# A change to a kernel

A Trainium2 kernel in Tile for eight cores. Each change is traced through the code before it is run; then its result is given, and at the end why.

## The inputs

From the reference program:

~~~python
D_MODEL = 1024
BATCH = 1
SEQ = 2048
DEPTH = 1
MIX_WIDTH = D_MODEL
RWKV_WIDTH = MIX_WIDTH // 2
POOL_WIDTH = MIX_WIDTH - RWKV_WIDTH
HEAD_DIM = 64
RWKV_HEADS = RWKV_WIDTH // HEAD_DIM
DECAY_LORA = 64
AAA_LORA = 64
GATE_LORA = 128
POOL_WINDOWS = (2, 4, 8, 16)
POOL_GROUPS = len(POOL_WINDOWS)
POOL_GROUP_DIM = POOL_WIDTH // POOL_GROUPS
RWKV_COLS = 3 * RWKV_WIDTH + DECAY_LORA + AAA_LORA + GATE_LORA
IN_COLS = RWKV_COLS + POOL_WIDTH
RWKV_SPLITS = (RWKV_WIDTH, 2 * RWKV_WIDTH, 3 * RWKV_WIDTH,
               3 * RWKV_WIDTH + DECAY_LORA, 3 * RWKV_WIDTH + DECAY_LORA + AAA_LORA)
D_FF = 2816
CONV_WIDTH = 3
NORM_EPS = 1e-6
GN_EPS = 64e-5
kernel_name = 'hymba_rwkv7_pool_convffn'
_drawn_inputs = setup_float32
def setup_float32(seed: int = 0) -> dict:
    key = jax.random.key(0)
    ks = jax.random.split(key, 24)
    n = lambda k, s: jax.random.normal(k, s, jnp.float32)
    L = DEPTH
    return {
        'x': n(ks[0], (BATCH, SEQ, D_MODEL)),
        'pre_mix_norm': 1.0 + 0.05 * n(ks[1], (L, D_MODEL)),
        'w_in': n(ks[2], (L, D_MODEL, IN_COLS)) * D_MODEL ** -0.5,
        'mu_shift': jax.random.uniform(ks[3], (L, RWKV_COLS), jnp.float32),
        'w0': -1.0 + 0.5 * n(ks[4], (L, RWKV_WIDTH)),
        'w_decay_up': n(ks[5], (L, DECAY_LORA, RWKV_WIDTH)) * 0.5 * DECAY_LORA ** -0.5,
        'a0': 0.1 * n(ks[6], (L, RWKV_WIDTH)),
        'w_aaa_up': n(ks[7], (L, AAA_LORA, RWKV_WIDTH)) * 0.5 * AAA_LORA ** -0.5,
        'w_gate_up': n(ks[8], (L, GATE_LORA, RWKV_WIDTH)) * GATE_LORA ** -0.5,
        'k_k': 0.85 + 0.05 * n(ks[9], (L, RWKV_WIDTH)),
        'k_a': 1.0 + 0.05 * n(ks[10], (L, RWKV_WIDTH)),
        'r_k': 0.1 * n(ks[11], (L, RWKV_HEADS, HEAD_DIM)),
        'ln_x_w': 1.0 + 0.05 * n(ks[12], (L, RWKV_WIDTH)),
        'ln_x_b': 0.01 * n(ks[13], (L, RWKV_WIDTH)),
        'w_pool': n(ks[14], (L, POOL_GROUPS, POOL_GROUP_DIM, POOL_GROUP_DIM)) * POOL_GROUP_DIM ** -0.5,
        'pool_scale': 1.0 + 0.05 * n(ks[15], (L, POOL_WIDTH)),
        'w_out': n(ks[16], (L, MIX_WIDTH, D_MODEL)) * MIX_WIDTH ** -0.5,
        'post_mix_norm': 1.0 + 0.05 * n(ks[17], (L, D_MODEL)),
        'pre_ffn_norm': 1.0 + 0.05 * n(ks[18], (L, D_MODEL)),
        'w_up': n(ks[19], (L, D_MODEL, 2 * D_FF)) * D_MODEL ** -0.5,
        'conv_w': n(ks[20], (L, CONV_WIDTH, 2 * D_FF)) * CONV_WIDTH ** -0.5,
        'conv_b': 0.01 * n(ks[21], (L, 2 * D_FF)),
        'w_down': n(ks[22], (L, D_FF, D_MODEL)) * D_FF ** -0.5,
        'post_ffn_norm': 1.0 + 0.05 * n(ks[23], (L, D_MODEL)),
    }
def setup_float32(seed=0):
    import zlib
    import numpy as np
    out = dict(_drawn_inputs(seed))
    spreads = {}
    factors = {'k_k': 8.0, 'ln_x_b': 8.0, 'conv_b': 6.668}
    for name, (base, spread) in spreads.items():
        noise = np.random.default_rng([zlib.crc32(name.encode()), seed]).standard_normal(out[name].shape)
        drawn = base * np.exp(spread * noise) if base else spread * noise
        out[name] = jnp.asarray(drawn.astype(out[name].dtype))
    for name, factor in factors.items():
        out[name] = (out[name] * factor).astype(out[name].dtype)
    return out
def setup_inputs():
    return {k: jnp.asarray(v).astype(jnp.bfloat16) for k, v in setup_float32(0).items()}
~~~

## The kernel

This version passes the check below. Parts that the changes do not touch are left out, as marked.

~~~python
import math
import ml_dtypes
import numpy as np
from contextlib import ExitStack
import concourse.bass as bass
from concourse import mybir
BF = mybir.dt.bfloat16
F32 = mybir.dt.float32
I32 = mybir.dt.int32
AF = mybir.ActivationFunctionType
OP = mybir.AluOpType
AX = mybir.AxisListType
GROUPS = [list(range(8))]
DECAY_C = math.exp(-0.5)
WINDOWS = (2, 4, 8, 16)
def input_shard_spec():
    return {}
def _constants():
    p = np.arange(128)[:, None]
    f = np.arange(128)[None, :]
    s = p % 64
    t64 = np.arange(64)[None, :]
    cols = {}
    cols["ident"] = (p == f)
    cols["tri"] = (p // 64 == f // 64) & (p <= f)
    cols["tris"] = (p // 64 == f // 64) & (p < f)
    cols["blkc"] = (p // 64 == np.arange(2)[None, :])
    cols["one"] = (p >= 0) & (f >= 0)
    cols["i64"] = (s == t64)
    cols["cen"] = 1.0 * (p == f) - (p // 64 == f // 64) / 64.0
    cols["ma"] = (s < t64)
    cols["mr"] = (s <= t64)
    cols["l0"] = (s // 2 == t64 // 2) & (s <= t64)
    for i in range(1, 6):
        m = 1 << i
        cols["n%d" % i] = ((s // (2 * m) == t64 // (2 * m)) & (s % (2 * m) >= m) & (t64 % (2 * m) < m)) | (s == t64)
    for g, w in enumerate(WINDOWS):
        cols["band%d" % g] = 1.0 * ((p <= f) & (p > f - w)) - w * (p == f)
        t16 = np.arange(16)[None, :]
        cols["prev%d" % g] = (p - 128 > t16 - w)
        cols["halo%d" % g] = (p < 16) & (p - 16 > t16 - w)
    off, parts, at = {}, [], 0
    for k, v in cols.items():
        v = np.broadcast_to(np.asarray(v, dtype=np.float32), (128, v.shape[1]))
        off[k] = (at, at + v.shape[1])
        at += v.shape[1]
        parts.append(v)
    cb = np.concatenate(parts, axis=1).astype(ml_dtypes.bfloat16)
    tab = np.zeros((8, 128, 80), np.float32)
    for c in range(8):
        for g, w in enumerate(WINDOWS):
            cnt = np.minimum(256 * c + np.arange(16) + 1, w)
# ... lines 53 to 56 left out
    for c in range(8):
        for g, w in enumerate(WINDOWS):
            cnt = np.minimum(256 * c + np.arange(128) + 1, w)
            band0[c, :, g, :] = 1.0 * ((p <= f) & (p > f - w)) - cnt[None, :] * (p == f)
    return cb, off, tab.reshape(1024, 80), band0.reshape(1024, 512).astype(ml_dtypes.bfloat16)
def kernel(tc, ins, outs):
    nc = tc.nc
    V, A, G, PE = nc.vector, nc.scalar, nc.gpsimd, nc.tensor
    mm = PE.matmul
# ... lines 66 to 68 left out
    band_d = nc.inline_tensor(band_np)
    pid_s = nc.sync.partition_id()
    pid_v = nc.vector.partition_id()
    x_d = ins["x"]
    top = ExitStack()
    cst = top.enter_context(tc.sbuf_pool(name="cst", bufs=1))
    wbig = top.enter_context(tc.sbuf_pool(name="wbig", bufs=1))
    sA = ExitStack()
    tA = sA.enter_context(tc.sbuf_pool(name="tA", bufs=1))
    sW = ExitStack()
    t1 = sW.enter_context(tc.sbuf_pool(name="win", bufs=1, side="right"))
    ps = top.enter_context(tc.psum_pool(name="ps", bufs=4))
    ph = top.enter_context(tc.psum_pool(name="ph", bufs=4))
    def bank(shape, dt=F32):
        return ps.tile(shape, dt, name="bk", tag="bk")
    def hold(shape, dt=F32):
        return ph.tile(shape, dt, name="hd", tag="hd")
    vd = cst.tile([128, 48], F32, name="vd")
    V.memset(vd[:, 32:33], -0.5)
    wz = t1.tile([128, 512], BF, name="wz")
    V.memset(wz[:], 0.0)
    pw = ph.tile([128, 512], F32, name="hd", tag="hd")
    hn = t1.tile([128, 3, 1024], BF, name="hn")
    scr = t1.tile([128, 2, 1024], BF, name="scr")
    xh = t1.tile([16, 1024], BF, name="xh")
    xt = cst.tile([128, 2, 1024], BF, name="xt")
    cb = cst.tile([128, cb_np.shape[1]], BF, name="cb")
    tab = cst.tile([128, 80], F32, name="tab")
    nc.sync.dma_start(out=xt[:, 0, :], in_=x_d[0, bass.ds(pid_s * 256, 128), :])
    nc.sync.dma_start(out=xt[:, 1, :], in_=x_d[0, bass.ds(pid_s * 256 + 128, 128), :])
    nc.sync.dma_start(out=xh[:], in_=x_d[0, bass.ds((pid_s * 256 + 2032) % 2048, 16), :])
    nc.scalar.dma_start(out=cb[:, 0:128], in_=cb_d[:, 0:128])
    def C(k):
        return cb[:, off[k][0]:off[k][1]]
    ident = C("ident")
    place = [("pre_mix_norm", 8), ("mu_shift", 14), ("a0", 4), ("k_k", 4), ("k_a", 4), ("r_k", 4), ("pool_scale", 4),
             ("pre_ffn_norm", 8)]
    nv = sum(n for _, n in place)
    vec = t1.tile([nv, 128], BF, name="vec")
    vo, at = {}, 0
    for i, (k, n) in enumerate(place):
        vo[k] = at
        ap = ins[k]
        ap = ap[:, :].rearrange("o (r c) -> (o r) c", c=128) if k != "r_k" else ap[0, :, :].rearrange("(r h) c -> r (h c)", h=2)
        (nc.gpsimd if i % 2 else nc.scalar).dma_start(out=vec[at:at + n, :], in_=ap)
        at += n
    A.activation(vd[:, 40:41], vd[:, 32:33], AF.Exp)
    nc.sync.dma_start(out=tab[:], in_=tab_d[bass.ds(pid_s * 128, 128), :])
    wi = ins["w_in"]
    wt = {}
    def load_in(k, c0, n, pool):
        wt[k] = pool.tile([128, 8, n], BF, name="win_" + k)
        nc.sync.dma_start(out=wt[k][:], in_=wi[0, :, c0:c0 + n].rearrange("(k p) f -> p k f", p=128))
    wd = t1.tile([128, 512], BF, name="wd")
    w0t = t1.tile([1, 512], BF, name="w0t")
    load_in("l", 1536, 256, t1)
    nc.scalar.dma_start(out=cb[:, 128:], in_=cb_d[:, 128:])
    nc.gpsimd.dma_start(out=wd[0:64, :], in_=ins["w_decay_up"][0, :, :])
    nc.gpsimd.dma_start(out=wd[64:128, :], in_=ins["w_aaa_up"][0, :, :])
    nc.gpsimd.dma_start(out=w0t[:], in_=ins["w0"][:, :])
    load_in("k", 512, 512, t1)
    load_in("v", 1024, 512, t1)
    load_in("r", 0, 512, tA)
    load_in("p", 1792, 512, tA)
    wg = cst.tile([128, 512], BF, name="wg")
    wpl = cst.tile([128, 4, 128], BF, name="wpl")
    rows = cst.tile([128, 2, 512], BF, name="rows")
    grow = cst.tile([128, 2, 1024], BF, name="grow")
    band0 = tA.tile([128, 4, 128], BF, name="band0")
    nc.sync.dma_start(out=wg[:], in_=ins["w_gate_up"][0, :, :])
    nc.sync.dma_start(out=wpl[:], in_=ins["w_pool"][0, :, :, :].rearrange("g c d -> c g d"))
    nc.sync.dma_start(out=band0[:].rearrange("p g t -> p (g t)"), in_=band_d[bass.ds(pid_s * 128, 128), :])
    for i, k in enumerate(("ln_x_w", "ln_x_b")):
        nc.sync.dma_start(out=rows[:, i, :], in_=ins[k][:, :].broadcast_to([128, 512]))
    wo = wbig.tile([128, 8, 1024], BF, name="wo")
    nc.sync.dma_start(out=wo[:], in_=ins["w_out"][0, :, :].rearrange("(k p) f -> p k f", p=128))
    for i, k in enumerate(("post_mix_norm", "post_ffn_norm")):
        nc.sync.dma_start(out=grow[:, i, :], in_=ins[k][:, :].broadcast_to([128, 1024]))
    cvec = cst.tile([88, 2, 128], BF, name="cvec")
    for i, src in enumerate((ins["conv_w"][0, 2, :], ins["conv_w"][0, 1, :], ins["conv_w"][0, 0, :], ins["conv_b"][0, :])):
        nc.sync.dma_start(out=cvec[44 * (i % 2):44 * (i % 2) + 44, i // 2, :], in_=src.rearrange("(r c) -> r c", c=128))
    wu = []
    def load_up(i, dst):
        pair = []
        for half in range(2):
            t = dst(half)
            c0 = half * 2816 + 256 * i
            nc.sync.dma_start(out=t, in_=ins["w_up"][0, :, c0:c0 + 256].rearrange("(k p) f -> p k f", p=128))
            pair.append(t)
        wu.append(pair)
    wuA = wbig.tile([128, 4, 8, 256], BF, name="wuA")
    NPRE = 5
    for i in range(NPRE):
        if i < 2:
            load_up(i, lambda half: wuA[:, 2 * i + half, :, :])
        else:
            load_up(i, lambda half: wbig.tile([128, 8, 256], BF, name="wu%d_%d" % (i, half))[:])
    vc = cst.tile([128, nv], F32, name="vc")
    cvc = cst.tile([128, 2, 88], F32, name="cvc")
    omu, ha0, cka, hka = vd[:, 0:14], vd[:, 16:20], vd[:, 20:24], vd[:, 24:28]
    def col(k, i=0):
        return vc[:, vo[k] + i:vo[k] + i + 1]
    def rsqrt(out, x, n, pool, between=()):
        ti = pool.tile([128, n], I32, name="rs_i", bufs=2)
        t = pool.tile([128, n], F32, name="rs_t", bufs=2)
        y = pool.tile([128, n], F32, name="rs_y", bufs=2)
        V.tensor_scalar(ti[:], x.bitcast(I32), 1, None, OP.logical_shift_right)
        between = list(between)
        V.tensor_scalar(ti[:], ti[:], -1.0, float(0x5f3759df), OP.mult, OP.add)
        cur = ti[:].bitcast(F32)
        for last in (False, True):
            V.tensor_tensor(t[:], cur, cur, OP.mult)
            if between:
                between.pop(0)()
            V.scalar_tensor_tensor(t[:], t[:], -0.5, x, OP.mult, OP.mult)
            if between:
                between.pop(0)()
            V.scalar_tensor_tensor(out if last else y[:], t[:], 1.5, cur, OP.add, OP.mult)
            cur = y[:]
    st = cst.tile([128, 3, 4], F32, name="st")
    hT = tA.tile([128, 8, 272], BF, name="hT")
    ALL = {mybir.EngineType.PE, mybir.EngineType.Activation, mybir.EngineType.DVE, mybir.EngineType.Pool}
    order = ExitStack()
    order.enter_context(tc.manual_schedule(engines=ALL))
    def warm(n):
        for _ in range(n):
            mm(pw[:], lhsT=wz[:, 0:128], rhs=wz[:], start=True, stop=True)
    def sumsq(eng, src, n, dst, k):
        if eng is A:
            A.activation(scr[:n, 0, 0:k], src, AF.Square, accum_out=dst)
        else:
            V.scalar_tensor_tensor(scr[:n, 1, 0:k], src, 1.0, src, OP.mult, OP.mult, accum_out=dst)
    warm(10)
    pt = bank([128, nv], BF)
    PE.transpose(pt[:], vec[:], ident[:nv, :nv])
    warm(5)
# ... lines 205 to 211 left out
    for t in range(3):
        n = 128 if t < 2 else 16
        G.tensor_scalar(st[:n, t, 2:3], st[:n, t, 0:1], st[:n, t, 1:2], 1024e-6, OP.add, OP.add)
        G.tensor_tensor(st[:n, t, 3:4], st[:n, t, 2:3], vd[:n, 32:33], OP.pow)
    G.tensor_tensor(st[:16, 2, 3:4], st[:16, 2, 3:4], tab[:16, 64:65], OP.mult)
    for t in range(2):
        V.tensor_scalar(hn[:, t, :], xt[:, t, :], st[:, t, 3:4], 32.0, OP.mult, OP.mult)
    for t in range(2):
        for kq in range(2):
            pt = bank([128, 4, 128], BF)
            for k4 in range(4):
                PE.transpose(pt[:, k4, :], hn[:, t, 512 * kq + 128 * k4:512 * kq + 128 * k4 + 128], ident)
            o = hT[:, 4 * kq:4 * kq + 4, 16 + 128 * t:144 + 128 * t]
            nd = 4 - 4 * kq + 2 * kq * t
            if nd:
                V.tensor_tensor(o[:, 0:nd, :], pt[:, 0:nd, :], gcol[:, 4 * kq:4 * kq + nd].unsqueeze(2).broadcast_to([128, nd, 128]), OP.mult)
            for k4 in range(nd, 4):
                A.mul(o[:, k4, :], pt[:, k4, :], gcol[:, 4 * kq + k4:4 * kq + k4 + 1])
        warm(2)
        if t == 0:
            V.tensor_scalar(hn[:16, 2, :], xh[:], st[:16, 2, 3:4], 32.0, OP.mult, OP.mult)
    pt = bank([128, 8, 16], BF)
    for k in range(8):
        PE.transpose(pt[:, k, :], hn[:16, 2, 128 * k:128 * k + 128], ident[:16, :16])
    warm(2)
    V.tensor_tensor(hT[:, :, 0:16], pt[:], gcol.unsqueeze(2).broadcast_to([128, 8, 16]), OP.mult)
    V.tensor_scalar(omu, vc[:, vo["mu_shift"]:vo["mu_shift"] + 14], -1.0, 1.0, OP.mult, OP.add)
    V.tensor_scalar(ha0, vc[:, vo["a0"]:vo["a0"] + 4], 0.5, None, OP.mult)
    turn = [0]
    def proj(w, c, lo):
        turn[0] += 1
        pt = (hold if turn[0] % 2 else bank)([128, 272 - lo])
        for k in range(8):
            mm(pt[:], lhsT=w[:, k, 128 * c:128 * c + 128], rhs=hT[:, k, lo:272], start=(k == 0), stop=(k == 7))
        return pt
    def mix(pt, mi, out, pool=tA):
        tmp = pool.tile([128, 256], F32, name="mixt", bufs=3)
        A.mul(tmp[:], pt[:, 1:257], omu[:, mi:mi + 1])
        V.scalar_tensor_tensor(out, pt[:, 0:256], col("mu_shift", mi), tmp[:], OP.mult, OP.add)
    lo32 = t1.tile([128, 2, 256], F32, name="lo32")
    lora = t1.tile([128, 256], BF, name="lora")
    sg = tA.tile([128, 256], BF, name="sg")
    kb = t1.tile([128, 4, 256], BF, name="kb")
    kk = t1.tile([128, 4, 256], BF, name="kk")
    sq = t1.tile([128, 4, 256], BF, name="sq")
    lwb = t1.tile([128, 2, 512], BF, name="lwb")
    al = t1.tile([128, 4, 256], BF, name="al")
    eL = tA.tile([128, 4, 256], BF, name="eL")
    eM = t1.tile([128, 4, 256], BF, name="eM")
    eN = t1.tile([128, 4, 256], BF, name="eN")
    aN = t1.tile([128, 4, 256], BF, name="aN")
    ri = t1.tile([128, 4, 256], BF, name="ri")
    vb = tA.tile([128, 4, 256], BF, name="vb")
    km = tA.tile([128, 4, 256], BF, name="km")
    AR = tA.tile([128, 4, 2, 256], BF, name="AR")
    bt = tA.tile([128, 4, 256], BF, name="bt")
    kt = tA.tile([128, 4, 256], BF, name="kt")
    hq = t1.tile([128, 16], F32, name="hq")
    hr = t1.tile([128, 16], F32, name="hr")
    hb = t1.tile([128, 16, 64], BF, name="hb")
    def a4(x):
        return x.rearrange("p b (c t) -> p (b c) t", t=64)
    def kblock(b):
        mix(proj(wt["k"], b, 15), 4 + b, kb[:, b, :])
        V.tensor_scalar(kk[:, b, :], kb[:, b, :], col("k_k", b), -1.0, OP.mult, OP.mult)
        (G if b < 3 else V).tensor_tensor(sq[:, b, :], kk[:, b, :], kk[:, b, :], OP.mult)
    def alpha(b):
        pa = bank([128, 256])
        mm(pa[:], lhsT=wd[64:128, 128 * b:128 * b + 128], rhs=lora[64:128, :], start=True, stop=True)
        A.activation(al[:, b, :], pa[:], AF.Tanh, bias=ha0[:, b:b + 1], scale=0.5)
# ... lines 282 to 286 left out
    kblock(2)
    pzs = [bank([128, 512]), bank([128, 512])]
    for pz in pzs:
        mm(pz[:], lhsT=C("one")[0:1, :], rhs=w0t[:], start=True, stop=False)
    for t, pz in enumerate(pzs):
        mm(pz[:], lhsT=lora[0:64, 128 * t:128 * t + 128], rhs=wd[0:64, :], start=False, stop=True)
        lw = t1.tile([128, 512], F32, name="lw")
        A.activation(lw[:], pz[:], AF.Tanh, scale=0.5)
        V.tensor_scalar(lwb[:, t, :], lw[:], -0.5 * DECAY_C, -0.5 * DECAY_C, OP.mult, OP.add)
    kblock(3)
    alpha(0)
    alpha(1)
    pq = bank([128, 2, 8])
    for b in range(3):
        for t in range(2):
# ... lines 302 to 345 left out
    def mix_mul(pt, mi):
        tmps[mi] = tA.tile([128, 256], F32, name="mixt", bufs=3)
        A.mul(tmps[mi][:], pt[:, 1:257], omu[:, mi:mi + 1])
    def mix_add(pt, mi, out):
        V.scalar_tensor_tensor(out, pt[:, 0:256], col("mu_shift", mi), tmps[mi][:], OP.mult, OP.add)
# ... lines 351 to 361 left out
    AT = tA.tile([128, 2, 2, 8, 64], BF, name="AT")
    AI, TT = AT[:, 0, :, :, :], AT[:, 1, :, :, :]
    TN = tA.tile([128, 2, 8, 64], BF, name="TN")
    btd = tA.tile([128, 4, 256], BF, name="btd")
    ktd = tA.tile([128, 4, 256], BF, name="ktd")
    DG = tA.tile([128, 16, 64], BF, name="DG")
    i64 = C("i64")
    dec = a4(eL[:])[:, :, 63:64].broadcast_to([128, 16, 64])
    def wide(k):
        return C(k).unsqueeze(1).broadcast_to([128, 8, 64])
    def units():
        for u in range(8):
            for c2 in range(2):
                yield u, slice(64 * c2, 64 * c2 + 64)
# ... lines 376 to 386 left out
        V.tensor_tensor(AI[:, j, :, :], AI[:, j, :, :], wide("i64"), OP.add)
# ... lines 388 to 400 left out
    def level(i, slot_a=(), post=()):
        gs = []
        for j in range(2):
# ... lines 404 to 406 left out
            g = tA.tile([128, 8, 64], BF, name="gs", bufs=3)
# ... lines 408 to 432 left out
    sB = ExitStack()
    tB = sB.enter_context(tc.sbuf_pool(name="tB", bufs=1, side="right", reuse_waits="tile"))
    RHS = tB.tile([128, 2, 8, 128], BF, name="RHS", tag="s1")
    Bk = tB.tile([128, 2, 512], BF, name="Bk", tag="s4")
    Kk = tB.tile([128, 2, 512], BF, name="Kk")
    Vk = tB.tile([128, 2, 512], BF, name="Vk")
    Vu = tA.tile([128, 2, 512], BF, name="Vu")
    Gka = tB.tile([128, 2, 8, 64], BF, name="Gka")
    Gkr = tB.tile([128, 2, 8, 64], BF, name="Gkr")
    Gbr = tB.tile([128, 2, 8, 64], BF, name="Gbr")
    held = {}
    def p_gka(j):
        held["gka", j] = pg = bank([128, 8, 64])
        r = slice(64 * j, 64 * j + 64)
        for t in range(2):
            for b in range(4):
                for c2 in range(2):
                    tok = slice(128 * t + 64 * c2, 128 * t + 64 * c2 + 64)
                    mm(pg[64 * c2:64 * c2 + 64, 4 * t + b, :], lhsT=kt[r, b, tok], rhs=AR[r, b, 0, tok], start=True, stop=True)
    def p_tr(name, src, t):
        held[name, t] = pt = bank([128, 512], BF)
        for b in range(4):
            PE.transpose(pt[:, 128 * b:128 * b + 128], src[:, b, 128 * t:128 * t + 128], ident)
    def p_cen(t):
        held["cen", t] = pt = bank([128, 512])
        for b in range(4):
            mm(pt[:, 128 * b:128 * b + 128], lhsT=vb[:, b, 128 * t:128 * t + 128], rhs=C("cen"), start=True, stop=True)
    def p_akv(t):
        held["akv", t] = pv = bank([128, 8, 64])
        for h in range(8):
            b, j = h // 2, h % 2
            for c2 in range(2):
                r = slice(64 * c2, 64 * c2 + 64)
                mm(pv[r, h, :], lhsT=Gka[r, j, 4 * t + b, :], rhs=Vk[r, t, 64 * h:64 * h + 64], start=True, stop=True)
    def e_gka(j):
        V.tensor_tensor(Gka[:, j, :, :], held["gka", j][:], wide("ma"), OP.mult)
    def e_cp(name, dst, t, eng=None):
        src = held[name, t][:]
        (eng or A.copy)(dst, src.rearrange("p (h v) -> p h v", v=64) if len(dst.shape) == 3 and len(src.shape) == 2 else src)
    L = lambda f, *a: (lambda: f(*a))
# ... lines 473 to 481 left out
    def fill(n):
        for _ in range(n):
            if side:
                side.pop(0)()
    rb = tA.tile([128, 4, 256], BF, name="rb")
    rk = tA.tile([128, 4, 256], BF, name="rk")
    rp = {}
    def r_piece(b, part):
        if part == 0:
            rp[b] = bank([128, 257])
        for k in range(4 * part, 4 * part + 4):
            mm(rp[b][:], lhsT=wt["r"][:, k, 128 * b:128 * b + 128], rhs=hT[:, k, 15:272], start=(k == 0), stop=(k == 7))
    def r_post(b):
        mix_mul(rp[b], b)
        mix_add(rp[b], b, rb[:, b, :])
        V.tensor_tensor(AR[:, b, 1, :], rb[:, b, :], eL[:, b, :], OP.mult)
        A.mul(rk[:, b, :], rb[:, b, :], col("r_k", b))
    side = [L(r_piece, 0, 0), L(r_piece, 0, 1), L(r_piece, 1, 0), L(r_piece, 1, 1), L(r_post, 0),
            L(r_piece, 2, 0), L(r_piece, 2, 1), L(r_post, 1), L(r_piece, 3, 0), L(r_piece, 3, 1), L(r_post, 2), L(r_post, 3)]
    UW = tB.tile([128, 2, 8, 128], BF, name="UW", tag="s2")
    NM = tB.tile([128, 4, 4, 128], BF, name="NM")
    MN = tB.tile([128, 4, 2, 4, 64], BF, name="MN", tag="s5")
    for t in range(2):
        for hh in range(2):
            pu = hold([128, 4, 128])
            for h4 in range(4):
                h = 4 * hh + h4
                b, j = h // 2, h % 2
                for c2 in range(2):
                    r = slice(64 * c2, 64 * c2 + 64)
                    mm(pu[r, h4, :], lhsT=TT[r, j, 4 * t + b, :], rhs=RHS[r, t, h, :], start=True, stop=True)
            (V.tensor_copy if hh else A.copy)(UW[:, t, 4 * hh:4 * hh + 4, :], pu[:])
        e_cp("ktd", Kk[:, t, :], t)
        fill(2)
        for c2 in range(2):
            c = 2 * t + c2
            r = slice(64 * c2, 64 * c2 + 64)
            p1 = hold([128, 512])
            for b in range(4):
                for j in range(2):
                    h = 2 * b + j
                    o = slice(64 * j, 64 * j + 64)
                    hs = slice(64 * h, 64 * h + 64)
                    if c == 0:
                        q = p1[o, 128 * b:128 * b + 128]
                        mm(q, lhsT=Bk[r, t, hs], rhs=UW[r, t, h, :], start=True, stop=False)
                        mm(q[:, 0:64], lhsT=Kk[r, t, hs], rhs=Vk[r, t, hs], start=False, stop=True)
                    else:
                        qm, qn = p1[o, 64 * b:64 * b + 64], p1[o, 256 + 64 * b:256 + 64 * b + 64]
                        mm(qm, lhsT=UW[r, t, h, 64:128], rhs=Bk[r, t, hs], start=True, stop=True)
# ... lines 532 to 534 left out
            if c == 0:
                q = p1[:].rearrange("p (b k) -> p b k", b=4)
                A.copy(NM[:, 0, :, 0:64], q[:, :, 0:64])
                V.tensor_tensor(NM[:, 0, :, 64:128], q[:, :, 64:128], dg, OP.add)
            else:
                q = p1[:].rearrange("p (a b k) -> p a b k", a=2, b=4)
                V.tensor_tensor(MN[:, c, 0, :, :], q[:, 0, :, :], dg, OP.add)
                A.copy(MN[:, c, 1, :, :], q[:, 1, :, :])
        fill(1)
    for c in range(1, 4):
        for hb_ in range(2):
            pc = hold([128, 2, 128])
            for b2 in range(2):
                b = 2 * hb_ + b2
                for j in range(2):
                    o = slice(64 * j, 64 * j + 64)
                    mm(pc[o, b2, :], lhsT=MN[o, c, 0, b, :], rhs=NM[o, c - 1, b, :], start=True, stop=False)
                    mm(pc[o, b2, 0:64], lhsT=i64[o, :], rhs=MN[o, c, 1, b, :], start=False, stop=True)
            (A.copy if hb_ else V.tensor_copy)(NM[:, c, 2 * hb_:2 * hb_ + 2, :], pc[:])
        if c < 3:
            fill(1)
    MX = tB.tile([128, 3, 4, 64], BF, name="MX")
    snd = tB.tile([128, 2, 4, 64], BF, name="snd")
    rcv = tB.tile([128, 8, 2, 4, 64], BF, name="rcv", tag="s3")
    def prodT(c):
        pm = bank([128, 4, 64])
        for b in range(4):
            for j in range(2):
                o = slice(64 * j, 64 * j + 64)
                prev = NM[o, max(c - 1, 0), b, 64:128]
                mm(pm[o, b, :], lhsT=prev, rhs=MN[o, c, 0, b, :] if c else i64[o, :], start=True, stop=True)
        return pm
    A.copy(snd[:, 0, :, :], prodT(3)[:])
    V.tensor_copy(snd[:, 1, :, :], NM[:, 3, :, 0:64])
    with tc.collective(replica_groups=GROUPS, shared_outs=[rcv[:]], sems=1) as cc:
        (recv,) = cc.sems
        inc = cc.remote_dma_broadcast_einops(
            rcv[:].rearrange("p r a b k -> p r (a b k)"), snd[:].rearrange("p a b k -> p (a b k)"),
            remote_sem=recv, repeat="R p f -> S p R f")
        cc.wait_inc(recv, inc, acquire=[rcv[:]])
    order.close()
    fill(99)
    for t in range(2):
        p_tr("vu", vb, t)
        e_cp("vu", Vu[:, t, :], t)
    for j in range(2):
        r = slice(64 * j, 64 * j + 64)
        for src, dst in ((bt, Gbr), (kt, Gkr)):
            pg = bank([128, 8, 64])
            for t in range(2):
                for b in range(4):
                    for c2 in range(2):
                        tok = slice(128 * t + 64 * c2, 128 * t + 64 * c2 + 64)
                        mm(pg[64 * c2:64 * c2 + 64, 4 * t + b, :], lhsT=src[r, b, tok], rhs=AR[r, b, 1, tok], start=True, stop=True)
            if dst is Gbr:
                V.tensor_tensor(dst[:, j, :, :], pg[:], wide("mr"), OP.mult)
            else:
                A.copy(dst[:, j, :, :], pg[:])
                G.tensor_tensor(dst[:, j, :, :], dst[:, j, :, :], wide("mr"), OP.mult)
    G.tensor_tensor(rk[:], rk[:], km[:], OP.mult)
    QT = tB.tile([128, 2, 2, 4, 64], BF, name="QT")
    def qt(c2):
        r = slice(64 * c2, 64 * c2 + 64)
        pq = bank([128, 8, 64])
        for t in range(2):
            for b in range(4):
                for j in range(2):
                    h = 2 * b + j
                    mm(pq[64 * j:64 * j + 64, 4 * t + b, :], lhsT=UW[r, t, h, 64:128],
                       rhs=Gbr[r, j, 4 * t + b, :], start=True, stop=True)
        for t in range(2):
            tok = slice(128 * t + 64 * c2, 128 * t + 64 * c2 + 64)
            V.tensor_tensor(QT[:, c2, t, :, :], pq[:, 4 * t:4 * t + 4, :], AR[:, :, 1, tok], OP.add)
    pY = [hold([128, 2, 4, 64]), hold([128, 2, 4, 64])]
    def yloc(t):
        for h in range(8):
            b, j = h // 2, h % 2
            for c2 in range(2):
                r = slice(64 * c2, 64 * c2 + 64)
                mm(pY[j][r, t, b, :], lhsT=Gbr[r, j, 4 * t + b, :], rhs=UW[r, t, h, 0:64], start=(t == 0 and b == 0), stop=False)
                mm(pY[j][r, t, b, :], lhsT=Gkr[r, j, 4 * t + b, :], rhs=Vk[r, t, 64 * h:64 * h + 64], start=False, stop=False)
    wgt = tB.tile([128, 2, 512], BF, name="wgt")
    zg = tB.tile([128, 2, 512], BF, name="zg")
    def gates(t):
        pb = bank([128, 8])
        for b in range(4):
            mm(pb[:, 2 * b:2 * b + 2], lhsT=rk[:, b, 128 * t:128 * t + 128], rhs=C("blkc"), start=True, stop=True)
        bo = tB.tile([128, 8], F32, name="bo", bufs=2)
        A.copy(bo[:], pb[:])
        pg = bank([128, 512])
        mm(pg[:], lhsT=sg[:, 128 * t:128 * t + 128], rhs=wg[:], start=True, stop=True)
        gt = tB.tile([128, 512], BF, name="gt", bufs=2)
        A.copy(gt[:], pg[:])
        G.tensor_tensor(wgt[:, t, :], gt[:], rows[:, 0, :], OP.mult)
        G.tensor_tensor(zg[:, t, :].rearrange("p (h v) -> p h v", v=64), Vu[:, t, :].rearrange("p (h v) -> p h v", v=64),
                        bo[:].unsqueeze(2).broadcast_to([128, 8, 64]), OP.mult)
        G.tensor_tensor(zg[:, t, :], zg[:, t, :], rows[:, 1, :], OP.add)
        G.tensor_tensor(zg[:, t, :], zg[:, t, :], gt[:], OP.mult)
    upt = tB.tile([128, 2, 512], BF, name="upt", tag="s4")
    uph = tB.tile([16, 512], BF, name="uph")
    pp = {}
    def p_piece(t, part):
        lo, n, dst = ((16, 128, upt[:, 0, :]), (144, 128, upt[:, 1, :]), (0, 16, uph[:]))[t]
        if part == 0:
            pp[t] = bank([128, 512])
        for k in range(2 * part, 2 * part + 2):
            mm(pp[t][:n, :], lhsT=hT[:, k, lo:lo + n], rhs=wt["p"][:, k, :], start=(k == 0), stop=(k == 7))
        if part == 3:
            A.copy(dst, pp[t][:n, :])
    def mxc(c):
        A.copy(MX[:, c, :, :], prodT(c)[:])
# ... lines 646 to 648 left out
    SA = tB.tile([128, 8, 4, 64], BF, name="SA")
    SC = tB.tile([128, 4, 4, 64], BF, name="SC")
# ... lines 651 to 653 left out
    for i in range(1, 7):
        for hb_ in range(2):
            pc = ps.tile([128, 2, 64], F32, name="bk", tag="bk")
            bs = slice(2 * hb_, 2 * hb_ + 2)
            for b2 in range(2):
                b = 2 * hb_ + b2
                for j in range(2):
                    o = slice(64 * j, 64 * j + 64)
                    prev = rcv[o, 0, 1, b, :] if i == 1 else SA[o, i, b, :]
                    mm(pc[o, b2, :], lhsT=rcv[o, i, 0, b, :], rhs=prev, start=True, stop=True)
            V.tensor_tensor(SA[:, i + 1, bs, :], pc[:], rcv[:, i, 1, bs, :], OP.add)
        V.scalar_tensor_tensor(SC[:, 0, :, :], SA[:, i + 1, :, :], tab[:, 73 + i:74 + i], SC[:, 0, :, :], OP.mult, OP.add)
        fill(2 if i < 6 else 0)
    for c in (2, 1, 0):
        pc = bank([128, 4, 64])
        for b in range(4):
            for j in range(2):
                o = slice(64 * j, 64 * j + 64)
                mm(pc[o, b, :], lhsT=MX[o, c, b, :], rhs=SC[o, 0, b, :], start=True, stop=True)
        V.tensor_tensor(SC[:, c + 1, :, :], pc[:], NM[:, c, :, 0:64], OP.add)
    pd = tB.tile([128, 4, 256], BF, name="pd")
    ym = tA.tile([128, 8, 256], BF, name="ym")
    def pool_all():
        fill(99)
        for g in range(4):
            gs_ = slice(128 * g, 128 * g + 128)
            pt = bank([128, 256])
            mm(pt[:, 0:128], lhsT=upt[:, 0, gs_], rhs=band0[:, g, :], start=True, stop=False)
            mm(pt[:, 0:16], lhsT=uph[:, gs_], rhs=C("halo%d" % g)[0:16, :], start=False, stop=True)
# ... lines 683 to 686 left out
        for g in range(4):
            pt = bank([128, 256])
            mm(pt[:], lhsT=wpl[:, g, :], rhs=pd[:, g, :], start=True, stop=True)
            A.mul(ym[:, 4 + g, :], pt[:], col("pool_scale", g))
    x2 = cst.tile([128, 2, 1024], BF, name="x2")
    h2 = tB.tile([128, 2, 1024], BF, name="h2", tag="s1")
    h2T = cst.tile([128, 8, 258], BF, name="h2T")
    hal = cst.tile([128, 9, 16], BF, name="hal")
    hs = cst.tile([128, 16], BF, name="hs")
    V.memset(hal[:, 0, :], 0.0)
    scr2 = tB.tile([128, 1024], BF, name="scr2")
    yb = tB.tile([128, 2, 512], BF, name="yb")
    yw = tB.tile([128, 2, 8, 64], F32, name="yw", tag="s2")
    ysq = tB.tile([128, 2, 2, 4, 64], F32, name="ysq", tag="s5")
    gst = tB.tile([128, 3, 2, 8], F32, name="gst")
    ss = tB.tile([128, 2, 8], F32, name="ss")
    pos = {}
    for t in (1, 0):
        for h in range(8):
            b, j = h // 2, h % 2
            o = slice(64 * j, 64 * j + 64)
            for c2 in range(2):
                mm(pY[j][64 * c2:64 * c2 + 64, t, b, :], lhsT=QT[o, c2, t, b, :], rhs=SC[o, 2 * t + c2, b, :], start=False, stop=(t == 0 and b == 3))
    def gnorm():
        def hv(x, j):
            return x.rearrange("p t (b j v) -> p t b j v", j=2, v=64)[:, :, :, j, :]
        for j in range(2):
            A.activation(ysq[:, j, :, :, :], pY[j][:], AF.Square)
        for j in range(2):
            V.reduce_sum(gst[:, 0, :, :].rearrange("p t (b j) -> p t b j", j=2)[:, :, :, j], ysq[:, j, :, :, :], axis=AX.X)
        V.tensor_scalar(gst[:, 1, :, :], gst[:, 0, :, :], 1.0 / 64, 64e-5, OP.mult, OP.add)
        rsqrt(gst[:, 2, :, :].rearrange("p t h -> p (t h)"), gst[:, 1, :, :].rearrange("p t h -> p (t h)"), 16, tB)
        for t in (1, 0):
# ... lines 720 to 723 left out
        for t in (1, 0):
            V.tensor_tensor(yb[:, t, :].rearrange("p (h v) -> p h v", v=64), yw[:, t, :, :],
                            gst[:, 2, t, :].unsqueeze(2).broadcast_to([128, 8, 64]), OP.mult)
            V.tensor_tensor(yb[:, t, :], yb[:, t, :], zg[:, t, :], OP.add)
    def wout(t, ks):
        for n in range(2):
            if (t, n) not in pos:
                pos[t, n] = hold([128, 512])
            for k in ks:
                mm(pos[t, n][:], lhsT=ym[:, k, 128 * t:128 * t + 128], rhs=wo[:, k, 512 * n:512 * n + 512], start=(k == 4), stop=(k == 3))
    def ytr(t):
        pt = bank([128, 512], BF)
        for b in range(4):
            PE.transpose(pt[:, 128 * b:128 * b + 128], yb[:, t, 128 * b:128 * b + 128], ident)
        A.copy(ym[:, 0:4, 128 * t:128 * t + 128], pt[:].rearrange("p (b t) -> p b t", b=4))
    def rstd(dst, s0, s1):
        G.tensor_scalar(dst, s0, s1, 1.0 / 1024, OP.add, OP.mult)
        G.tensor_scalar(dst, dst, 1e-6, None, OP.add)
        G.tensor_tensor(dst, dst, vd[:, 32:33], OP.pow)
    xg = tB.tile([128, 2, 1024], F32, name="xg", tag="s3")
    def norm1(t):
        s_ = ss[:, t, :]
        for n in range(2):
            s = slice(512 * n, 512 * n + 512)
            A.activation(scr2[:, s], pos[t, n][:], AF.Square, accum_out=s_[:, n:n + 1])
            V.tensor_tensor(xg[:, t, s], pos[t, n][:], grow[:, 0, s], OP.mult)
        rstd(s_[:, 2:3], s_[:, 0:1], s_[:, 1:2])
        for n in range(2):
            s = slice(512 * n, 512 * n + 512)
            V.scalar_tensor_tensor(x2[:, t, s], xg[:, t, s], s_[:, 2:3], xt[:, t, s], OP.mult, OP.add)
            A.activation(scr2[:, s], x2[:, t, s], AF.Square, accum_out=s_[:, 4 + n:5 + n])
    def norm2(t):
        s_ = ss[:, t, :]
        rstd(s_[:, 6:7], s_[:, 4:5], s_[:, 5:6])
        V.tensor_scalar(h2[:, t, :], x2[:, t, :], s_[:, 6:7], None, OP.mult)
        gcol2 = vc[:, vo["pre_ffn_norm"]:vo["pre_ffn_norm"] + 8]
        for kq in range(2):
            pt = bank([128, 4, 128], BF)
            for k4 in range(4):
                PE.transpose(pt[:, k4, :], h2[:, t, 512 * kq + 128 * k4:512 * kq + 128 * k4 + 128], ident)
            o = h2T[:, 4 * kq:4 * kq + 4, 2 + 128 * t:130 + 128 * t]
            if kq == 0:
                V.tensor_tensor(o, pt[:], gcol2[:, 0:4].unsqueeze(2).broadcast_to([128, 4, 128]), OP.mult)
            else:
                for k4 in range(4):
                    A.mul(o[:, k4, :], pt[:, k4, :], gcol2[:, 4 + k4:5 + k4])
    def halo():
        V.tensor_copy(hs[:].rearrange("p (k t) -> p k t", t=2), h2T[:, :, 256:258])
        with tc.collective(replica_groups=GROUPS, shared_outs=[hal[:, 1:9, :]], sems=1) as cc:
            (recv,) = cc.sems
            inc = cc.remote_dma_broadcast_einops(hal[:, 1:9, :], hs[:], remote_sem=recv, repeat="R p f -> S p R f")
            cc.wait_inc(recv, inc, acquire=[hal[:, 1:9, :]])
    gnorm()
    pool_all()
    wout(1, (4, 5, 6, 7))
    ytr(1)
    wout(1, (0, 1, 2, 3))
    norm1(1)
    wout(0, (4, 5, 6, 7))
    ytr(0)
    wout(0, (0, 1, 2, 3))
    norm2(1)
    halo()
    norm1(0)
    norm2(0)
    pt = bank([128, 2, 128], BF)
    for i in range(2):
        PE.transpose(pt[:, i, 0:88], cvec[:, i, :], ident[:88, :88])
    V.tensor_copy(cvc[:], pt[:, :, 0:88])
    V.tensor_copy(h2T[:, :, 0:2], hal[:, bass.ds(pid_v, 1), :].rearrange("p o (k t) -> p (o k) t", t=2))
    sB.close()
    sA.close()
    fp = top.enter_context(tc.sbuf_pool(name="ffn", bufs=1, side="right", reuse_waits="tile"))
    fa = top.enter_context(tc.sbuf_pool(name="ffa", bufs=1))
    wdn = []
    for i in range(11):
        if i >= 2 and i < 8:
            load_up(i + 3, lambda half: fp.tile([128, 8, 256], BF, name="wu%d_%d" % (i + 3, half))[:])
        t = fp.tile([128, 2, 1024], BF, name="wdn%d" % i)
        nc.sync.dma_start(out=t[:], in_=ins["w_down"][0, 256 * i:256 * i + 256, :].rearrange("(k p) f -> p k f", p=128))
        wdn.append(t)
    act = fa.tile([128, 22, 256], BF, name="act")
    ev = [wbig.tile([128, 8, 1024], BF, name="ev0", tag="wo"), wbig.tile([128, 8, 1024], BF, name="ev1", tag="wuA")]
    dn = {}
    for n in range(2):
        dn[0, n] = hold([128, 512])
    def down(j, t):
        for n in range(2):
            mm(dn[t, n][:], lhsT=act[:, j, 128 * t:128 * t + 128], rhs=wdn[j // 2][:, j % 2, 512 * n:512 * n + 512],
               start=(j == 0), stop=(j == 21))
    def w_c(tap, i):
        return (cvc[:, 0, i:i + 1], cvc[:, 0, 44 + i:45 + i], cvc[:, 1, i:i + 1], cvc[:, 1, 44 + i:45 + i])[tap]
    for j in range(22):
        cv = []
        for half in range(2):
            pu = bank([128, 258])
            for k in range(8):
                mm(pu[:], lhsT=wu[j // 2][half][:, k, 128 * (j % 2):128 * (j % 2) + 128], rhs=h2T[:, k, :], start=(k == 0), stop=(k == 7))
            i = 22 * half + j
            c0 = fa.tile([128, 256], F32, name="c0", bufs=4)
            A.activation(c0[:], pu[:, 2:258], AF.Identity, bias=w_c(3, i), scale=w_c(0, i))
            V.scalar_tensor_tensor(c0[:], pu[:, 1:257], w_c(1, i), c0[:], OP.mult, OP.add)
            c1 = fa.tile([128, 256], BF if half else F32, name="c1_%d" % half, bufs=3)
            V.scalar_tensor_tensor(c1[:], pu[:, 0:256], w_c(2, i), c0[:], OP.mult, OP.add)
            cv.append(c1)
        ge = fa.tile([128, 256], BF, name="ge", bufs=3)
        A.activation(ge[:], cv[0][:], AF.Gelu_apprx_tanh)
        V.tensor_tensor(act[:, j, :], ge[:], cv[1][:], OP.mult)
        if j > 1:
            down(j - 2, 0)
    down(20, 0)
    down(21, 0)
    scr3 = fa.tile([128, 512], BF, name="scr3", bufs=2)
    def finish(t):
        ss = fa.tile([128, 8], F32, name="sf", bufs=2)
        fo = fa.tile([128, 1024], BF, name="fo", bufs=2)
        for n in range(2):
            A.activation(scr3[:], dn[t, n][:], AF.Square, accum_out=ss[:, n:n + 1])
        V.tensor_tensor(ss[:, 2:3], ss[:, 0:1], ss[:, 1:2], OP.add)
        V.tensor_scalar(ss[:, 2:3], ss[:, 2:3], 1.0 / 1024, 1e-6, OP.mult, OP.add)
        G.tensor_tensor(ss[:, 3:4], ss[:, 2:3], vd[:, 32:33], OP.pow)
        for n in range(2):
            s = slice(512 * n, 512 * n + 512)
            V.scalar_tensor_tensor(fo[:, s], dn[t, n][:], ss[:, 3:4], grow[:, 1, s], OP.mult, OP.mult)
        V.tensor_tensor(fo[:], fo[:], x2[:, t, :], OP.add)
        with tc.collective(replica_groups=GROUPS, shared_outs=[ev[t][:]], sems=1) as cc:
            (recv,) = cc.sems
            inc = cc.remote_dma_broadcast_einops(ev[t][:], fo[:], remote_sem=recv, repeat="R p f -> S p R f")
            cc.wait_inc(recv, inc, acquire=[ev[t][:]])
        nc.sync.dma_start(out=outs[0][0, :, :].rearrange("(r t p) f -> p t r f", r=8, t=2)[:, t, :, :], in_=ev[t][:])
    finish(0)
    for n in range(2):
        dn[1, n] = hold([128, 512])
    for j in range(22):
        down(j, 1)
    finish(1)
    top.close()
~~~

## The check

Each version is built for the chip and then run in the instruction-level simulator with its race detector on. The run must end, and the outputs must be finite and agree with the reference within bounds. A version can fail by a data race, a semaphore race, a deadlock, NaN or inf, wrong values, a read of memory that it has not written, or a refusal by the build. The simulator fills memory that was never written with NaN and refuses most reads of bytes that still belong to an earlier tile. Tile gives a tile its slot at its first write; tiles of one tag take their slots in the order in which the code first writes them, while other ready work may be reordered; a deadlock over slots is found when the kernel is built.

## Change 1, to the kernel above

~~~diff
--- before.py
+++ after.py
@@ -4,6 +4,7 @@
 from contextlib import ExitStack
 import concourse.bass as bass
 from concourse import mybir
+from concourse.replica_groups import get_cc_xor_peer_info
 BF = mybir.dt.bfloat16
 F32 = mybir.dt.float32
 I32 = mybir.dt.int32
@@ -803,7 +804,19 @@
         nc.sync.dma_start(out=t[:], in_=ins["w_down"][0, 256 * i:256 * i + 256, :].rearrange("(k p) f -> p k f", p=128))
         wdn.append(t)
     act = fa.tile([128, 22, 256], BF, name="act")
-    ev = [wbig.tile([128, 8, 1024], BF, name="ev0", tag="wo"), wbig.tile([128, 8, 1024], BF, name="ev1", tag="wuA")]
+    ev0 = wbig.tile([128, 8, 1024], BF, name="ev0", tag="wo")
+    ev1 = wbig.tile([128, 2, 8, 512], BF, name="ev1", tag="wuA")
+    x2r = fa.tile([128, 2, 512], BF, name="x2r")
+    grow2 = fa.tile([128, 512], BF, name="grow2")
+    for n in range(2):
+        for q in range(2):
+            nc.sync.dma_start(out=x2r[64 * n:64 * n + 64, q, :], in_=x2[64 * q:64 * q + 64, 1, 512 * n:512 * n + 512])
+        nc.sync.dma_start(out=grow2[64 * n:64 * n + 64, :], in_=ins["post_ffn_norm"][:, 512 * n:512 * n + 512].broadcast_to([64, 512]))
+    fold = fa.tile([128, 128], F32, name="fold")
+    for n in range(2):
+        V.tensor_copy(fold[:, 64 * n:64 * n + 64], C("i64"))
+    last = ExitStack()
+    cc = last.enter_context(tc.collective(replica_groups=GROUPS, shared_outs=[ev0[:], ev1[:]], sems=3))
     dn = {}
     for n in range(2):
         dn[0, n] = hold([128, 512])
@@ -833,28 +846,62 @@
             down(j - 2, 0)
     down(20, 0)
     down(21, 0)
-    scr3 = fa.tile([128, 512], BF, name="scr3", bufs=2)
-    def finish(t):
-        ss = fa.tile([128, 8], F32, name="sf", bufs=2)
-        fo = fa.tile([128, 1024], BF, name="fo", bufs=2)
-        for n in range(2):
-            A.activation(scr3[:], dn[t, n][:], AF.Square, accum_out=ss[:, n:n + 1])
-        V.tensor_tensor(ss[:, 2:3], ss[:, 0:1], ss[:, 1:2], OP.add)
-        V.tensor_scalar(ss[:, 2:3], ss[:, 2:3], 1.0 / 1024, 1e-6, OP.mult, OP.add)
-        G.tensor_tensor(ss[:, 3:4], ss[:, 2:3], vd[:, 32:33], OP.pow)
-        for n in range(2):
-            s = slice(512 * n, 512 * n + 512)
-            V.scalar_tensor_tensor(fo[:, s], dn[t, n][:], ss[:, 3:4], grow[:, 1, s], OP.mult, OP.mult)
-        V.tensor_tensor(fo[:], fo[:], x2[:, t, :], OP.add)
-        with tc.collective(replica_groups=GROUPS, shared_outs=[ev[t][:]], sems=1) as cc:
-            (recv,) = cc.sems
-            inc = cc.remote_dma_broadcast_einops(ev[t][:], fo[:], remote_sem=recv, repeat="R p f -> S p R f")
-            cc.wait_inc(recv, inc, acquire=[ev[t][:]])
-        nc.sync.dma_start(out=outs[0][0, :, :].rearrange("(r t p) f -> p t r f", r=8, t=2)[:, t, :, :], in_=ev[t][:])
-    finish(0)
+    def deliver(sem, own, slots, store):
+        for arm in tc.SwitchCoreId([mybir.EngineType.Pool]):
+            rank = arm.logical % 8
+            def to_root(r):
+                return get_cc_xor_peer_info(arm.logical - rank + r, r, node_id_4=arm.node_id_4)
+            if rank:
+                to = to_root(rank)
+                cc.remote_dma(slots[:, rank, :], own, remote_sem=sem, pid=to.peer_pid, routing_id=to.peer_routing_id,
+                              dma_engine_mask=to.peer_dma_mask)
+            else:
+                cc.wait_entry_barrier(synchronizes=[slots])
+                cc.wait_inc(sem, sum(to_root(r).peer_dma_mask.bit_count() for r in range(1, 8)), acquire=[slots])
+        store()
+    out_r = outs[0][0, :, :].rearrange("(r t p) f -> p t r f", r=8, t=2)
+    fo = fa.tile([128, 1024], BF, name="fo")
+    sf = fa.tile([128, 3, 8], F32, name="sf")
+    scr3 = fa.tile([128, 512], BF, name="scr3")
+    xg3 = fa.tile([128, 2, 512], F32, name="xg3")
+    def root(dst, src):
+        V.tensor_scalar(dst, src, 1.0 / 1024, 1e-6, OP.mult, OP.add)
+        G.tensor_tensor(dst, dst, vd[:, 32:33], OP.pow)
     for n in range(2):
-        dn[1, n] = hold([128, 512])
-    for j in range(22):
-        down(j, 1)
-    finish(1)
+        A.activation(scr3[:], dn[0, n][:], AF.Square, accum_out=sf[:, 0, n:n + 1])
+    V.tensor_tensor(sf[:, 0, 2:3], sf[:, 0, 0:1], sf[:, 0, 1:2], OP.add)
+    root(sf[:, 0, 3:4], sf[:, 0, 2:3])
+    for n in range(2):
+        s = slice(512 * n, 512 * n + 512)
+        V.scalar_tensor_tensor(fo[:, s], dn[0, n][:], sf[:, 0, 3:4], grow[:, 1, s], OP.mult, OP.mult)
+    V.tensor_tensor(fo[:], fo[:], x2[:, 0, :], OP.add)
+    def store0():
+        nc.scalar.dma_start(out=out_r[:, 0, 0, :], in_=fo[:])
+        nc.sync.dma_start(out=out_r[:, 0, 1:8, :], in_=ev0[:, 1:8, :])
+    deliver(cc.sems[0], fo[:], ev0[:], store0)
+    def finish(q):
+        d = dl[q]
+        A.activation(scr3[:], d[:], AF.Square, accum_out=sf[:, 1 + q, 0:1])
+        V.tensor_tensor(xg3[:, q, :], d[:], grow2[:], OP.mult)
+        pt = bank([128, 1])
+        mm(pt[:], lhsT=fold[:], rhs=sf[:, 1 + q, 0:1], start=True, stop=True)
+        root(sf[:, 1 + q, 3:4], pt[:])
+        fq = fa.tile([128, 512], BF, name="fq%d" % q)
+        V.scalar_tensor_tensor(fq[:], xg3[:, q, :], sf[:, 1 + q, 3:4], x2r[:, q, :], OP.mult, OP.add)
+        def store():
+            for n in range(2):
+                h = slice(64 * n, 64 * n + 64)
+                to = out_r[64 * q:64 * q + 64, 1, :, 512 * n:512 * n + 512]
+                eng = nc.sync if n else nc.scalar
+                eng.dma_start(out=to[:, 0, :], in_=fq[h, :])
+                eng.dma_start(out=to[:, 1:8, :], in_=ev1[h, q, 1:8, :])
+        deliver(cc.sems[1 + q], fq[:], ev1[:, q, :, :], store)
+    dl = [hold([128, 512]), hold([128, 512])]
+    for q in range(2):
+        for j in range(22):
+            for n in range(2):
+                mm(dl[q][64 * n:64 * n + 64, :], lhsT=act[:, j, 128 + 64 * q:192 + 64 * q],
+                   rhs=wdn[j // 2][:, j % 2, 512 * n:512 * n + 512], start=(j == 0), stop=(j == 21))
+        finish(q)
+    last.close()
     top.close()
~~~

### Trace

1. Hunks in order.
- The import adds `get_cc_xor_peer_info`.
- `ev0` stays `[128, 8, 1024]` on tag `wo`. `ev1` becomes `[128, 2, 8, 512]` on tag `wuA`.
- `x2r`, `grow2` and `fold` are new in `fa`. One collective with three semaphores opens before the FFN loop.
- The two old broadcasts go. `deliver` sends to rank 0 only, under `SwitchCoreId` on Pool, and then calls `store()`.
- Row block 0 keeps `dn[0, n]`. Row block 1 becomes `dl[q]`, with partition halves for the column halves, norm sums through `fold`, and per-`q` stores.

2. Space, in bytes per partition.
- `cst`: 192 `vd`, 4096 `xt`, 3716 `cb` (1858 columns), 320 `tab`, 1024 `wg`, 1024 `wpl`, 2048 `rows`, 4096 `grow`, 512 `cvec`, 200 `vc`, 704 `cvc`, 48 `st`, 4096 `x2`, 4128 `h2T`, 288 `hal`, 32 `hs`: 26524.
- `wbig`: 16384 + 16384 + 6·4096 = 57344.
- `ffn`: 12·4096 + 11·4096 = 94208.
- `ffa`: `act` 11264, `c0` 4096, `c1` 3072 + 1536, `ge` 1536, `x2r` 2048, `grow2` 1024, `fold` 512, `fo` 2048, `sf` 96, `scr3` 1024, `xg3` 4096, two `fq` 2048: 34400.
- The sum is 212476. The Trainium skill's SBUF page gives 224 − 16 KiB, about 208 KiB or 212992. Only a few hundred bytes remain; rounding tiles to 32 bytes costs 68. It fits narrowly, provided the left-out lines put no further tile in `cst`.

3. Does row block 1 land where its operands expect? `dl[q][64n+p, f]` is token `128 + 64q + p`, column `512n + f`. `x2r[64n+p, q, f]` comes from `x2[64q+p, 1, 512n+f]`, and `grow2[64n:64n+64]` holds columns `512n` on. These agree. First trip q=0, j=0, n=0 writes partitions 0–63 from `act[:, 0, 128:192]`; the middle trip q=0, j=11, n=1 uses `wdn[5][:, 1, 512:1024]`; the last, q=1, j=21, n=1, uses `act[:, 21, 192:256]` and `wdn[10][:, 1, 512:1024]`. All are in range.

4. Can the start of n=1 clear the partial sum of n=0 in the same bank? At j=0 both set `start`. n=0 covers quadrants 0 and 1, n=1 quadrants 2 and 3. The Trainium skill's PSUM page makes the zero region the bank times the quadrants written and calls groups in different quadrants independent. The output slice `64 * n:64 * n + 64` closes it.

5. Is the norm sum right? `fold[k, m]` is 1 where `k % 64 == m % 64`, since `i64` is copied into both halves. The product with `sf[:, 1 + q, 0:1]` therefore adds the two column halves of a token and gives the sum to both. Both operands are fp32 in SBUF and the output is one fp32 PSUM column. `V.tensor_scalar` reads it; `G.tensor_tensor` touches only `sf` and `vd`, both SBUF. Every `sf` column read has been written: columns 0, 1, 2, 3 for row 0, and 0 and 3 for rows 1 and 2.

6. PSUM slots: tag `hd` has four, two for `dn` and two for `dl`, and `dn` is written first. `pt` takes a `bk` slot after the conv tiles have been read. No cycle shows. ACT and DVE both read `d`, and Tile orders accesses of one bank by two engines.

7. Can opening the collective before the loop deadlock? `ev1` needs `wuA` freed, and `wuA` is read at j = 0..3. `order` was closed, and the loop has no Pool instruction, so a readiness signal waiting for those matmuls holds up nothing they need. Non-root ranks wait on root only through the entry barrier. Pool then runs delivery 0, the pow of q=0, delivery 1, the pow of q=1, delivery 2. Root waits for senders that never wait on root's later work, so no cycle shows.

8. Do counts match? Rank r uses `to_root(r)` with core `base + r` and xor r. Root sums the same call over r = 1..7, so the masks match. Each of the three deliveries has its own semaphore, and the wait is for the full total of the seven sends. The calls' own counting and the repeated `wait_entry_barrier` are builder behaviour; the Trainium skill does not say.

9. Who writes the bytes that each store reads? On rank 0, slots 1..7 are filled by peers and acquired in the `else` arm; slot 0 is skipped, with `fo` or `fq` stored instead. That is sound.

10. What of rank 3? It takes the `if rank:` arm: `cc.remote_dma(slots[:, rank, :], own, ...)` writes root's slot 3. No sender targets rank 3, and it runs neither `wait_inc` nor an acquire. Yet `store()` stands after the `for arm` loop, on the sync and scalar queues, outside the Pool-only switch. Rank 3 therefore runs `nc.sync.dma_start(out=out_r[:, 0, 1:8, :], in_=ev0[:, 1:8, :])`, and later the `ev1[h, q, 1:8, :]` stores.

11. Does anything write `ev0` on rank 3 first? The old broadcast filled every rank's tile; it is removed. No memset or copy to `ev0` or `ev1` is printed. `ev0` reuses the slot of `wo`, `ev1` that of `wuA`, so those bytes were last written as weights. The remaining candidate is `shared_outs=[ev0[:], ev1[:]]`, which names them without supplying data; whether it hands over ownership is not visible.

12. Could this stay harmless? If the simulator lets these reads through and only core 0's output is compared, the result is right: root's blocks are complete. If the other cores' outputs are compared, they hold weights in rows of other ranks and their own `fo` in rank 0's place. The stated check refuses a read of bytes that still belong to an earlier tile, and this read comes before any comparison.

13. Weighing: arithmetic, quadrants, slots and space close, the last by a few hundred bytes. The first fault met is the read on ranks 1 to 7 of `ev0[:, 1:8, :]`, which nothing writes there, on every schedule; wrong outputs on those ranks come after it. The design looks aimed at core 0 alone, so a pass remains possible if the collective's declaration counts as taking the bytes. The forecast is a refused read of another tile's data.

Verdict before the run: it reads memory that it has not written, or goes out of bounds (chance of passing: 45 in 100).

### Result

The version read memory that it had not written, or went out of bounds.

~~~text
concourse.bass_interp.WorkerFailure: Worker process crashed during simulation: 4 (exit code 1)
Worker 4 raised RuntimeError: Attempt to read data for sbuf tensor ev1_2232 (id: 164) accessed memory that's potentially conflicting with
- wuA_180 (line 160, id: 29)
~~~

## Trying a fix

Steps 10 and 11 found this fault: the message's worker 4 is a non-root rank, which reads `ev1` through the `store()` after the switch, over bytes of `wuA` that nothing has replaced. Both deliveries of `ev1` and the one of `ev0` share that line, so one move into the root's arm mends all three.

~~~diff
--- before.py
+++ after.py
@@ -848,5 +848,5 @@
     down(21, 0)
     def deliver(sem, own, slots, store):
-        for arm in tc.SwitchCoreId([mybir.EngineType.Pool]):
+        for arm in tc.SwitchCoreId([mybir.EngineType.Pool, mybir.EngineType.SP, mybir.EngineType.Activation]):
             rank = arm.logical % 8
             def to_root(r):
@@ -859,5 +859,5 @@
                 cc.wait_entry_barrier(synchronizes=[slots])
                 cc.wait_inc(sem, sum(to_root(r).peer_dma_mask.bit_count() for r in range(1, 8)), acquire=[slots])
-        store()
+                store()
     out_r = outs[0][0, :, :].rearrange("(r t p) f -> p t r f", r=8, t=2)
     fo = fa.tile([128, 1024], BF, name="fo")
~~~

Only rank 0 now reads `ev0` and `ev1`, inside the arm whose `wait_inc` acquires them, so no core reads the old weights. The stores run on the sync and scalar queues, hence the two added engines. New risks are the engine name SP, Activation branching around its DMAs, and outputs of ranks 1 to 7 that nobody writes. Counts and space are unchanged, and no peer waits on the root's stores. A pass is somewhat likelier than not. Chance of passing: 62 in 100.

The patched version passed the check.

The run confirms that keeping `store()` in the root's arm cures the refused read; the patched version was not run on a chip. The gather to rank 0 and the split over the sync and scalar queues stay. What it gives up is some freedom of order: each delivery is now one unit that also takes in SP and Activation. `ev0` has its store mended by the same line, though no run tested it alone. The count in `wait_inc` held.

## Why change 1 failed

The rule that decides is the check's refusal of a read of bytes that still belong to an earlier tile. `acquire=[slots]` stands only in the root's arm, and where the arms join the other arms' counts are padded up to the largest, so on the other ranks the read was let go without any data having arrived.

In the kernel before the change, `repeat="R p f -> S p R f"` pushed every rank's block to every core.

On a chip (not run) those cores would store old weights into `out_r`. Whether that harms depends on whose output is used, which is not printed.

The trace in hindsight. The forecast was right, by the real cause: steps 10 and 11 decided it.

One false step: 13, "the first fault met is the read on ranks 1 to 7 of `ev0[:, 1:8, :]`". The message names `ev1`. Why `ev0` was not named does not follow from the printed lines.

The recounted space sum stands: 212476 bytes, a few hundred left. The run got past the build, so that doubt and the slot cycle of step 6 are settled. The patched version opens the collective in the same place and ran to its end, which settles the deadlock of step 7 and the counts that step 8 left open. Step 11's doubt is settled too for `ev1`: `shared_outs` did not hand over its bytes. Step 12's second fault, wrong rows on other ranks, is gone in the patched version, which stores nothing there and still passed.

To carry over. When a broadcast to all cores becomes a gather to one core, check each later read of the receive tile on the cores that now receive nothing, and see that it stands under the same core condition as the receive, or that something else writes those bytes on the other cores first.
